# A change to a kernel

A Trainium2 kernel in raw Bass. Each change is traced through the code before it is run; then its result is given, and at the end why.

## The inputs

From the reference program:

~~~python
D_MODEL = 1024
BATCH = 1
SEQ = 1024
DEPTH = 2
GRID_W = 64
CTX_LEN = 256
CONV_WIDTH = 512
CONV_K = 3
N_HEADS = 8
N_KV_HEADS = 2
GROUP = N_HEADS // N_KV_HEADS
HEAD_DIM = 64
ATTN_WIDTH = N_HEADS * HEAD_DIM
KV_WIDTH = N_KV_HEADS * HEAD_DIM
WINDOW = 128
BLOCK = 128
ROPE_THETA = 10000.0
ROPE_FREQS = HEAD_DIM // 4
EPS = 1e-6
NEG = -1e30
IN_COLS = 4 * CONV_WIDTH + 2 * ATTN_WIDTH + 2 * KV_WIDTH + 2 * D_MODEL
kernel_name = "hybrid_conv_swa_dit_block"
_drawn_inputs = setup_inputs
def setup_inputs(seed: int = 0) -> dict:
    key = jax.random.key(seed)
    ks = jax.random.split(key, 14)
    nrm = jax.random.normal
    f32 = jnp.float32
    return {
        "x": nrm(ks[0], (BATCH, SEQ, D_MODEL), f32),
        "c": nrm(ks[1], (BATCH, D_MODEL), f32),
        "ctx": nrm(ks[2], (BATCH, CTX_LEN, D_MODEL), f32),
        "c_ctx": nrm(ks[3], (D_MODEL,), f32),
        "norm_w": 1.0 + 0.02 * nrm(ks[4], (DEPTH, D_MODEL), f32),
        "w_mod": nrm(ks[5], (DEPTH, D_MODEL, 3 * D_MODEL), f32) * (0.5 * D_MODEL ** -0.5),
        "b_mod": 0.01 * nrm(ks[6], (DEPTH, 3 * D_MODEL), f32),
        "w_in": nrm(ks[7], (DEPTH, D_MODEL, IN_COLS), f32) * D_MODEL ** -0.5,
        "conv_w": nrm(ks[8], (DEPTH, CONV_K, CONV_WIDTH), f32) * CONV_K ** -0.5,
        "w_a_out": nrm(ks[9], (DEPTH, CONV_WIDTH, D_MODEL), f32) * CONV_WIDTH ** -0.5,
        "w_b_out": nrm(ks[10], (DEPTH, ATTN_WIDTH, D_MODEL), f32) * ATTN_WIDTH ** -0.5,
        "attn_sink": 0.5 * nrm(ks[11], (DEPTH, N_HEADS), f32),
        "w_o": nrm(ks[12], (DEPTH, D_MODEL, D_MODEL), f32) * D_MODEL ** -0.5,
        "final_norm_w": 1.0 + 0.02 * nrm(ks[13], (D_MODEL,), f32),
    }
def setup_inputs(seed=0):
    import zlib
    import numpy as np
    out = dict(_drawn_inputs(seed))
    spreads = {}
    factors = {'ctx': 5.613, 'norm_w': 7.302, 'b_mod': 6.476, 'attn_sink': 8.0, 'final_norm_w': 2.742}
    for name, (base, spread) in spreads.items():
        noise = np.random.default_rng([zlib.crc32(name.encode()), seed]).standard_normal(out[name].shape)
        drawn = base * np.exp(spread * noise) if base else spread * noise
        out[name] = __import__('jax').numpy.asarray(drawn.astype(out[name].dtype))
    for name, factor in factors.items():
        out[name] = (out[name] * factor).astype(out[name].dtype)
    return out
~~~

## The kernel

This version passes the check below. Parts that the changes do not touch are left out, as marked.

~~~python
import concourse.bass as bass
import numpy as np
from concourse import mybir
from contextlib import ExitStack
F32 = mybir.dt.float32
F32R = mybir.dt.float32r
BF16 = mybir.dt.bfloat16
ACT = mybir.ActivationFunctionType
ALU = mybir.AluOpType
AX = mybir.AxisListType
D, SEQ, CTX, DEPTH, GRID_W = 1024, 1024, 256, 2, 64
CONV, CONV_K, HEADS, KV_HEADS, HD = 512, 3, 8, 2, 64
ATT, BLK, EPS, NEG = HEADS * HD, 128, 1e-6, -1e30
SCALE = HD ** -0.5
P = 128
KT = D // P
CT = CONV // P
PAIRS = HEADS // 2
TOK = SEQ + CTX
C_B, C_C, C_U, C_Z = 0, CONV, 2 * CONV, 3 * CONV
C_Q = 4 * CONV
C_K = C_Q + ATT
C_V = C_K + KV_HEADS * HD
C_ZB = C_V + KV_HEADS * HD
C_GA = C_ZB + ATT
C_GB = C_GA + D
IN_COLS = C_GB + D
CH = 512
X_PARTS = 4
MODS = 3 * KT
MG = 2 * P
SHIFT_SCALE = 2 * D // MG
class Stream:
    def __init__(self, name, tokens, key0):
        self.name, self.T, self.key0 = name, tokens, key0
        self.chunks = [(o, min(CH, tokens - o)) for o in range(0, tokens, CH)]
        self.nch = len(self.chunks)
        self.blocks = tokens // BLK
        self.lat = name == "lat"
    def key_tiles(self, b):
        own = [k for k in (b - 1, b, b + 1) if 0 <= k < self.blocks] if self.lat else []
        return own + [SEQ // BLK + k for k in range(CTX // BLK)]
    def rounds(self, b):
        t = self.key_tiles(b)
        return [t[n:n + 2] for n in range(0, len(t), 2)]
    def round_of(self, b):
        return sum(len(self.rounds(n)) for n in range(b))
LAT = Stream("lat", SEQ, 0)
CTXS = Stream("ctx", CTX, SEQ)
SIDE_TILES = 3
LEAD, FIRST = 4, 10
# ... lines 52 to 55 left out
    at = first
# ... lines 57 to 64 left out
def early(st, b):
    return b >= 2 and len(st.rounds(b - 2)) > 2
def late(st, b):
    return b >= 1 and len(st.rounds(b - 1)) <= 2
def slots_done(parts):
    return [(t, c) for part in parts for t, c, k in part if k == KT - 1]
BODY = {"kv": [1, 1], "attn": [1] * 4, "mixb": [2, 2], "conv": [1] * 4, "mixa": [1, 1, 2] * 2,
        "wout": [1, 1]}
START = {"att_done": 1, "mod_part": 1, "exp_done": 1, "m_done": 1, "pt_copied": 1, "pt_done": 2, "qk_done": 1,
         "tap_done": 1, "slot_read": 1, "av_done": 1, "gb_out": 16}
class Phase:
    def __init__(self, kind, st, layer, base, tile0, slot0, round0, av0):
        self.kind, self.st, self.layer, self.base = kind, st, layer, base
        self.tile0, self.slot0, self.round0, self.av0 = tile0, slot0, round0, av0
def mod_groups(ph):
    if ph.kind != "conv" or ph.layer > 0:
        return 0, 0, 0
    first, layer = (0, 1) if ph.st is LAT else (SHIFT_SCALE, 0)
    return (MODS * P // MG - first) // CT, first, layer
def lows(r):
    return r - r // 3, r // 3
def make_phases():
    order = [("load", CTXS, 0), ("stat", CTXS, 0), ("mod", None, 0)]
    for layer in range(DEPTH):
        last = layer == DEPTH - 1
        for st in (CTXS, LAT):
            order.append(("norm", st, layer))
            if last and st is CTXS:
                order.append(("stat", LAT, layer))
            order.append(("kv", st, layer))
            if last and st is CTXS:
                continue
            order += [(k, st, layer) for k in ("attn", "mixb", "conv", "mixa", "msplit")]
            if not last and st is CTXS:
                order += [("load", LAT, layer), ("stat", LAT, layer)]
            elif not last:
                order += [("mod", None, layer + 1), ("stat", CTXS, layer + 1)]
            order.append(("wout", st, layer))
    order.append(("final", LAT, DEPTH))
    count, out = {k: v for k, v in START.items() if k not in ("slot_read", "av_done", "gb_out")}, []
    tile = slot = rnd = av = 0
    for kind, st, layer in order:
        out.append(Phase(kind, st, layer, dict(count), tile, slot, rnd, av))
        n = st.nch if st else 0
        tiles = slots = rounds = avs = 0
        gain = {}
        if kind == "mod":
            gain = {"mod_done": 1}
            if layer == 0:
                gain.update({"row_ready": SHIFT_SCALE, "row_copied": SHIFT_SCALE,
                             "row_turned": SHIFT_SCALE, "modv_ready": 1})
        elif kind == "load":
            gain = {"xt_mm": 2 * st.blocks, "xt_copied": 2 * st.blocks}
        elif kind == "stat":
            gain = {"sum_done": n, "rms_ready": n, "rstd_ready": n}
        elif kind in ("norm", "final"):
            gain = {}
            if kind == "final":
                gain = {"sum_done": n, "rms_ready": n, "rstd_ready": n}
            else:
                gain.update({"hn_ready": KT * n, "hf_ready": KT * n, "hh_ready": KT * n, "hl_pool": lows(KT * n)[0],
                             "hl_dve": lows(KT * n)[1]})
                if st.lat:
                    gain["x_spilled"] = 16
        elif kind == "kv":
            tiles, slots, rounds = 2, 2 * n, n
# ... lines 131 to 166 left out
        if kind in ("kv", "attn") and st.lat:
# ... lines 168 to 176 left out
def hybrid_block(nc, x, c, ctx, c_ctx, norm_w, w_mod, b_mod, w_in, conv_w, w_a_out, w_b_out,
                 attn_sink, w_o, final_norm_w, cos_t, sin_t, out):
    phases, n_tiles, counters = make_phases()
    stack = ExitStack()
    with stack:
        def sb(name, shape, dt=F32):
            return stack.enter_context(nc.sbuf_tensor(name, shape, dt))
        def zone(*sets):
            made = {}
            for n, tensors in enumerate(sets):
                with ExitStack() as z:
                    for name, shape, dt in tensors:
                        if n == len(sets) - 1:
                            made[name] = sb(name, shape, dt)
                        else:
                            made[name] = z.enter_context(nc.sbuf_tensor(name, shape, dt))
            return made
# ... lines 194 to 197 left out
        ones = sb("ones", [P, P])
# ... lines 199 to 201 left out
        V_NW = 2 * KT
        V_BM = V_NW + DEPTH * KT
        V_CW = V_BM + DEPTH * MODS
        V_FN = V_CW + DEPTH * CONV_K * CT
        V_ALL = V_FN + KT
# ... lines 207 to 264 left out
        acc = {"lat": z4["acc_lat"], "ctx": acc_ctx}
# ... lines 266 to 269 left out
        x_keep = nc.dram_tensor("x_keep", (P, KT, SEQ), F32).ap()
        gb_keep = nc.dram_tensor("gb_keep", (KT, P, SEQ), F32).ap()
        pp = stack.enter_context(nc.psum_tensor("pp", [P, 2, CH], F32))
        pS = stack.enter_context(nc.psum_tensor("pS", [P, 3 * CH], F32))
        pT = stack.enter_context(nc.psum_tensor("pT", [P, 2, CH], F32))
        pO = stack.enter_context(nc.psum_tensor("pO", [P, CH], F32))
        def new_sem(name):
            return stack.enter_context(nc.semaphore(name))
        sem = {n: new_sem(n) for n in counters}
# ... lines 279 to 290 left out
        def count(i, per, first):
            if type(i) is int:
                return max(i * per + first, 0)
            assert first > 0
            return i * per + first
        def at(name, ph, more=0, i=0, per=0):
            return count(i, per, ph.base.get(name, 0) + more)
        def slots_at(ph, s, i=0, per=0):
            return count(i, per, ph.slot0 + s + 1)
        def bank(ph, s):
            return (ph.slot0 + s) % 2
        def reads_at(ph, s, i=0, per=0):
            return count(i, per // 2, (ph.slot0 + s) // 2 + 1 + START["slot_read"])
        def before(ph, kind, of):
            return sum(of(p) for p in phases[:phases.index(ph)] if p.kind == kind)
        def after(ph, kind, st):
            return next(p for p in phases[phases.index(ph):] if (p.kind, p.st) == (kind, st))
        def gb_used(ph):
            return before(ph, "attn", lambda p: PAIRS * p.st.nch)
        def av_turn(ph):
            r = ph.st.round_of(ph.st.blocks)
            assert r % 2 == 0 and ph.av0 % 2 == 0 and ph.slot0 % 2 == 0 and ph.tile0 % 2 == 0
            return r
        def x_made(ph):
            made = next(p for p in phases if (p.kind, p.st, p.layer) == ("wout", LAT, ph.layer - 1))
            return (made.slot0 + KT * made.st.nch) // 2 + START["slot_read"]
        def s_of(ph):
            return 0 if ph.st.lat else 1
        def by_pair(eng, turn):
            with eng.Fori(0, KV_HEADS) as g:
                with eng.Fori(0, PAIRS // KV_HEADS) as j:
                    turn(g * (PAIRS // KV_HEADS) + j, g)
        @block.sync
        def _(sp):
            def load_tile(ph, j, src, i=0, per=0):
                n = ph.tile0 + j
                sp.wait_ge(sem["w_lo"], count(i, per, n - 1))
                dst = raw[:, n % 2, :].rearrange("p (k n) -> p k n", k=src.shape[1])
                sp.dma_start(dst, src).then_inc(raw_in[n % 2], 16)
            place_reg = sp.alloc_register("place")
            def place(value, size):
                sp.reg_mov(place_reg, value * (4 * size))
                return value
            def cols(w, layer, col, n=P):
                if type(col) is not int:
                    place(col, 1)
                return w[layer][:, :, bass.ds(col, n)]
# ... lines 338 to 342 left out
                sp.dma_start(vec_rows[rows:rows + r.shape[0], :], r).then_inc(vec_in, 16)
                rows += r.shape[0]
            assert rows == V_ALL
            sp.dma_start(sink[:], attn_sink.rearrange("(a l) h -> a (l h)", a=1)
                         .to_broadcast([P, DEPTH * HEADS])).then_inc(tab_in, 16)
            sp.dma_start(cos_s[:], cos_t).then_inc(tab_in, 16)
            sp.dma_start(sin_s[:], sin_t).then_inc(tab_in, 16)
            for ph in phases:
                L, st = ph.layer, ph.st
                if ph.kind == "mod":
                    for g in range(SHIFT_SCALE if L == 0 else 0):
                        sp.wait_ge(sem["row_ready"], at("row_ready", ph, g - 3))
                        sp.dma_start(wm[:, g % 4], w_mod_v[L][:, :, g * MG:(g + 1) * MG])\
                            .then_inc(wm_in[g % 4], 16)
                elif ph.kind == "load":
                    src = (x[0] if st.lat else ctx[0]).rearrange("(b p) n -> b p n", p=P)
                    if st.lat:
                        for j in range(2):
                            load_tile(after(ph, "wout", CTXS), j, cols(w_o_v, L, j * P))
                    sp.wait_ge(vec_mm, 1)
                    sp.wait_ge(sem["y_lo"], at("y_lo", ph))
                    sp.wait_ge(sem["row_ready"], at("row_ready", ph))
                    for b in range(st.blocks):
                        if b == 1:
# ... lines 367 to 398 left out
                elif ph.kind == "conv":
                    G, g0, ML = mod_groups(ph)
                    with sp.Fori(0, CT) as i:
                        for j, col in enumerate((C_C, C_U, C_Z, C_B)):
# ... lines 403 to 406 left out
                            src = cols(w_mod_v, ML, i * (G * MG) + (g0 + q) * MG, MG)
                            sp.wait_ge(sem["row_ready"], at("row_ready", ph, q, i, G))
                            if q == 0:
                                for s in (-2, -1):
# ... lines 411 to 463 left out
            def low_part(n, i=0, per=0):
                pool.wait_ge(sem["w_hi"], count(i, per, n + 1))
                pool.wait_ge(sem["w_lo"], count(i, per, n))
                pool.tensor_tensor(wL[:, n % 2, :], raw[:, n % 2, :], wH[:, n % 2, :].bitcast(F32),
                                   ALU.subtract).then_inc(sem["w_lo"], 1)
            def rope_sin(ph, n, i=0, per=0):
                off, w = ph.st.chunks[n]
                pool.wait_ge(sem["rope_shuf"], at("rope_shuf", ph, n + 1, i, per))
                pool.tensor_tensor(rsh[:, 0:w], rsh[:, 0:w], sin_s[:, off:off + w], ALU.mult)\
                    .then_inc(sem["rope_sin"], 1)
# ... lines 474 to 495 left out
                    def pool_pair(i, g, ph=ph, st=st, n=n):
                        rope_sin(ph, 0, i, n)
                        low_part(ph.tile0 + 2, i, 4)
                        for c_ in range(1, n):
                            rope_sin(ph, c_, i, n)
                        for b, parts in enumerate(fills(st)):
                            for t, c_ in slots_done(parts):
                                if c_ == n - 1:
                                    low_part(ph.tile0 + 3 + t, i, 4)
# ... lines 505 to 514 left out
        def _(act):
            def high_part(ph, j, i=0):
                n, body = ph.tile0 + j + 2, BODY[ph.kind]
                if j >= 0:
                    act.wait_ge(sem["mm_done"],
                                slots_at(ph, sum(body[:j + 1]) * ph.st.nch - 1, i, sum(body) * ph.st.nch))
                act.wait_ge(raw_in[n % 2], count(i, len(body) // 2 * 16, 16 * (n // 2 + 1)))
                act.activation(wH[:, n % 2, :], raw[:, n % 2, :], ACT.Copy)\
                    .then_inc(sem["w_hi"], 1)
            def square(ph, r, k, c_, i=0, per=0):
                st = ph.st
                off, w = st.chunks[c_]
                act.wait_ge(sem["sq_added"], at("sq_added", ph, r - 1, i, per))
                act.activation(sq[:, r % 2, 0:w], x_st[st.name][:, k, off:off + w], ACT.Square)\
                    .then_inc(sem["sq_ready"], 1)
            act.preload_act_table(ACT.Exp)
            act.wait_ge(vec_ready, 1)
            act.activation(silu_t[:], vec[:, 0:2 * KT], ACT.Tanh, scale=0.5).then_inc(silu_tanh, 1)
            first_kv = next(p for p in phases if p.kind == "kv")
            for ph in phases:
                L, st, n = ph.layer, ph.st, ph.st.nch if ph.st else 0
                if ph.kind == "mod":
                    for g in range(SHIFT_SCALE if L == 0 else 0):
                        act.wait_ge(sem["row_ready"], at("row_ready", ph, g + 1))
                        act.wait_ge(sem["row_turned"], at("row_turned", ph, g - 1))
                        act.activation(mrow0[:, g % 2], pS[0:2, (g % 2) * CH:(g % 2) * CH + MG],
                                       ACT.Copy).then_inc(sem["row_copied"], 1)
                    if L == 0:
                        high_part(first_kv, -2)
                        high_part(first_kv, -1)
                elif ph.kind == "load":
                    for b in range(st.blocks):
                        act.wait_ge(sem["xt_copied"], at("xt_copied", ph, 2 * (b + 1)))
                        act.wait_ge(sem["sq_added"], at("sq_added", ph, b))
                        act.activation(sq_block, x_st[st.name][:, :, b * P:(b + 1) * P],
                                       ACT.Square).then_inc(sem["sq_ready"], 1)
                elif ph.kind == "stat":
                    act.preload_act_table(ACT.Sqrt)
                    for c_, (off, w) in enumerate(st.chunks):
                        act.wait_ge(sem["sum_done"], at("sum_done", ph, c_ + 1))
                        act.activation(acc[st.name][:, off:off + w], pS[:, c_ * CH:c_ * CH + w],
                                       ACT.Sqrt, bias=eps[:, 0:1], scale=1.0 / D)\
                            .then_inc(sem["rms_ready"], 1)
                    act.preload_act_table(ACT.Exp)
                elif ph.kind == "norm":
                    act.wait_ge(sem["mm_done"], slots_at(ph, -1))
                    for r, (c_, k) in enumerate((c_, k) for c_ in range(n) for k in range(KT)):
                        off, w = st.chunks[c_]
                        act.wait_ge(sem["hn_ready"], at("hn_ready", ph, r + 1))
                        h = hn[:, r % 4, 0:w]
# ... lines 565 to 570 left out
                elif ph.kind == "final":
                    act.preload_act_table(ACT.Sqrt)
                    for c_ in range(n):
                        rows = slice(c_ * CH // P, (c_ + 1) * CH // P)
                        act.wait_ge(sem["sum_done"], at("sum_done", ph, c_ + 1))
                        act.activation(rstd[:, rows], pS[:, c_ * CH:c_ * CH + CH // P], ACT.Sqrt,
                                       bias=eps[:, 0:1], scale=1.0 / D)\
                            .then_inc(sem["rms_ready"], 1)
                    for b in range(SEQ // P):
                        act.wait_ge(sem["rstd_ready"], at("rstd_ready", ph, b * P // CH + 1))
                        act.wait_ge(sem["pt_done"], at("pt_done", ph, 2 * b + 1))
                        act.wait_ge(out_sent[b % 4], 16 * (b // 4))
# ... lines 583 to 585 left out
                    def v_high(c_, ph=ph, st=st):
                        off, w = st.chunks[c_]
                        act.wait_ge(sem["pt_done"], at("pt_done", ph, c_ + 1))
                        t0, nt = (st.key0 + off) // BLK, w // BLK
                        act.activation(v_all[:, t0:t0 + nt, :, 0:HD],
                                       pT[:, (ph.round0 + c_) % 2, 0:w]
                                       .rearrange("p (t g d) -> p t g d", t=nt, g=KV_HEADS),
                                       ACT.Copy).then_inc(sem["pt_hi"], 1)
# ... lines 594 to 623 left out
                elif ph.kind == "attn":
                    nb, R, steps = st.blocks, av_turn(ph), fills(st)
                    act.wait_ge(sem["x_spilled"], at("x_spilled", ph))
                    def act_pair(i, g, ph=ph, st=st, n=n, nb=nb, R=R, steps=steps):
                        def take_q(c_):
                            off, w = st.chunks[c_]
                            act.wait_ge(sem["mm_done"], slots_at(ph, c_, i, 4 * n))
                            free = "rope_out" if st.lat else "stack_lo"
                            act.wait_ge(sem[free], at(free, ph, c_, i, n))
                            act.activation(rraw[:, 0:w], pp[:, bank(ph, c_), 0:w], ACT.Copy)\
                                .then_inc(slot_read[bank(ph, c_)], 1)
                        def stack_q(c_):
                            off, w = st.chunks[c_]
                            if st.lat:
                                act.wait_ge(sem["rope_out"], at("rope_out", ph, c_ + 1, i, n))
                            else:
                                act.wait_ge(slot_read[bank(ph, c_)], reads_at(ph, c_, i, 4 * n))
                            act.wait_ge(sem["qk_done"], at("qk_done", ph, 0, i, nb))
                            r = rout if st.lat else rraw
                            act.activation(q_st[0:HD, 0, off:off + w], r[0:HD, 0:w], ACT.Copy)
                            act.activation(q_st[HD:P, 1, off:off + w], r[HD:P, 0:w], ACT.Copy)\
                                .then_inc(sem["stack_hi"], 1)
                        def pt_high(b, r):
                            rr = st.round_of(b) + r
                            w = len(st.rounds(b)[r]) * 2 * BLK
                            act.wait_ge(sem["pt_done"], at("pt_done", ph, rr + 1, i, R))
                            act.wait_ge(av_done[rr % 2],
                                        count(i, R // 2, START["av_done"] + ph.av0 // 2 + rr // 2))
                            act.activation(ptH[:, rr % 2, 0:w], pT[:, (ph.round0 + rr) % 2, 0:w],
                                           ACT.Copy).then_inc(sem["pt_hi"], 1)
# ... lines 654 to 675 left out
                        def take_out(o):
                            rr = st.round_of(o + 1) - 1
                            act.wait_ge(av_done[rr % 2], count(
                                i, R // 2, START["av_done"] + ph.av0 // 2 + rr // 2 + 1))
                            act.wait_ge(sem["att_done"], at("att_done", ph, o, i, nb))
                            act.activation(o_half[:], pO[HD:P, 0:2 * BLK], ACT.Copy)\
                                .then_inc(sem["att_half"], 1)
# ... lines 683 to 687 left out
                        for b, parts in enumerate(steps):
# ... lines 689 to 693 left out
                            if b < nb:
# ... lines 695 to 699 left out
                                W = len(st.key_tiles(b)) * BLK
# ... lines 701 to 725 left out
                elif ph.kind == "conv":
                    G = mod_groups(ph)[0]
                    def copy_row(q, i, ph=ph, st=st, G=G):
                        if q < G:
                            act.wait_ge(sem["row_ready"], at("row_ready", ph, q + 1, i, G))
                            act.wait_ge(sem["row_turned"], at("row_turned", ph, 0, i, 1))
                            act.activation(mrow[st.name][:, q], pS[0:2, q * CH:q * CH + MG],
                                           ACT.Copy).then_inc(sem["row_copied"], 1)
                    act.wait_ge(sem["mm_done"], slots_at(ph, -1))
                    act.wait_ge(sem["y_lo"], at("y_lo", ph))
# ... lines 736 to 783 left out
                    def wout_turn(i, more=True, ph=ph, n=n):
                        for j in range(2):
                            for c_ in range(n):
                                act.wait_ge(slot_read[bank(ph, j * n + c_)],
                                            reads_at(ph, j * n + c_, i, 2 * n))
                                square(ph, j * n + c_, i * 2 + j, c_, i, 2 * n)
                            if more:
                                high_part(ph, j, i)
# ... lines 792 to 799 left out
        def _(dve):
            def rope(ph, n, s, i=0, turn=0, slots=0):
                off, w = ph.st.chunks[n]
                dve.wait_ge(sem["stack_lo"], at("stack_lo", ph, n, i, turn))
                dve.wait_ge(slot_read[bank(ph, s)], reads_at(ph, s, i, slots))
                dve.tensor_tensor(rout[:, 0:w], rraw[:, 0:w], cos_s[:, off:off + w], ALU.mult)\
                    .then_inc(sem["rope_cos"], 1)
                dve.stream_shuffle(rsh[:, 0:w], rraw[:, 0:w], list(range(16, 32)) + list(range(16)))\
                    .then_inc(sem["rope_shuf"], 1)
                dve.wait_ge(sem["rope_cos"], at("rope_cos", ph, n + 1, i, turn))
                dve.wait_ge(sem["rope_sin"], at("rope_sin", ph, n + 1, i, turn))
                dve.tensor_tensor(rout[:, 0:w], rout[:, 0:w], rsh[:, 0:w], ALU.add)\
                    .then_inc(sem["rope_out"], 1)
            def low_part(ph, j, i=0, per=0):
                if ph.st is CTXS:
                    n = ph.tile0 + j + 2
                    dve.wait_ge(sem["w_hi"], count(i, per, n + 1))
                    dve.wait_ge(sem["w_lo"], count(i, per, n))
                    dve.tensor_tensor(wL[:, n % 2, :], raw[:, n % 2, :],
                                      wH[:, n % 2, :].bitcast(F32), ALU.subtract)\
                        .then_inc(sem["w_lo"], 1)
            def add_square(ph, r, c_, i=0, per=0):
                off, w = ph.st.chunks[c_]
                a = acc[ph.st.name][:, off:off + w]
                dve.wait_ge(sem["sq_ready"], at("sq_ready", ph, r + 1, i, per))
                dve.wait_ge(sem["sq_added"], at("sq_added", ph, r, i, per))
                dve.tensor_tensor(a, a, sq[:, r % 2, 0:w], ALU.add).then_inc(sem["sq_added"], 1)
            dve.wait_ge(vec_mm, 1)
            dve.tensor_copy(vec[:], pO[:, 0:V_ALL]).then_inc(vec_ready, 1)
            dve.wait_ge(tab_in, 48)
            dve.tensor_scalar(nsink[:], sink[:], -1.0, None, ALU.mult).then_inc(nsink_ready, 1)
            dve.wait_ge(vec_ready, 1)
            dve.wait_ge(silu_tanh, 1)
            dve.scalar_tensor_tensor(
                out=silu_c[:].rearrange("p (k s) -> p s k", s=2),
                in0=silu_t[:].rearrange("p (s k) -> p s k", s=2), scalar=1.0,
                in1=vec[:, 0:2 * KT].rearrange("p (s k) -> p s k", s=2),
                op0=ALU.add, op1=ALU.mult).then_inc(silu_ready, 1)
            dve.wait_ge(nsink_ready, 1)
            for ph in phases:
                L, st, n = ph.layer, ph.st, ph.st.nch if ph.st else 0
                s_ = s_of(ph) if st else 0
                if ph.kind == "mod":
                    if L == 0:
                        dve.wait_ge(sem["row_turned"], at("row_turned", ph, SHIFT_SCALE))
                        for s in range(2):
                            last = dve.scalar_tensor_tensor(
                                out=modv[:, L, 0:2 * KT, s],
                                in0=pO[:, 0:4 * KT].rearrange("p (t s) -> p t s", s=2)[:, :, s],
                                scalar=0.5, in1=vec[:, V_BM:V_BM + 2 * KT],
                                op0=ALU.mult, op1=ALU.add)
                        last.then_inc(sem["modv_ready"], 1)
                        dve.wait_ge(sem["modv_ready"], at("modv_ready", ph, 1))
                    dve.wait_ge(sem["mod_part"], at("mod_part", ph))
                    for s in range(2):
# ... lines 855 to 864 left out
                    def sum_squares(b, ph=ph, st=st):
                        dve.wait_ge(sem["sq_ready"], at("sq_ready", ph, b + 1))
                        dve.tensor_reduce(acc[st.name][:, b * P:(b + 1) * P],
                                          sq_block.rearrange("p k t -> p t k"), AX.X, ALU.add)\
                            .then_inc(sem["sq_added"], 1)
# ... lines 870 to 879 left out
                elif ph.kind == "stat":
                    rms = acc[st.name]
                    for c_, (off, w) in enumerate(st.chunks):
                        dve.wait_ge(sem["rms_ready"], at("rms_ready", ph, c_ + 1))
                        dve.reciprocal(rms[:, off:off + w], rms[:, off:off + w])\
                            .then_inc(sem["rstd_ready"], 1)
                elif ph.kind == "norm":
                    src, rms = x_st[st.name], acc[st.name]
                    def h_low(r, ph=ph):
                        off, w = ph.st.chunks[r // KT]
                        h = hH[:, r % KT, off:off + w].bitcast(F32)
                        dve.wait_ge(sem["hh_ready"], at("hh_ready", ph, r + 1))
                        dve.tensor_tensor(hL[:, r % KT, off:off + w], hn[:, r % 4, 0:w], h,
                                          ALU.subtract).then_inc(sem["hl_dve"], 1)
# ... lines 894 to 906 left out
                elif ph.kind == "final":
                    for c_ in range(n):
                        rows = slice(c_ * CH // P, (c_ + 1) * CH // P)
                        dve.wait_ge(sem["rms_ready"], at("rms_ready", ph, c_ + 1))
                        dve.reciprocal(rstd[:, rows], rstd[:, rows]).then_inc(sem["rstd_ready"], 1)
                    for b in range(SEQ // P):
                        dve.wait_ge(sem["rstd_ready"], at("rstd_ready", ph, b * P // CH + 1))
                        dve.wait_ge(sem["pt_done"], at("pt_done", ph, 2 * b + 2))
                        dve.wait_ge(out_sent[b % 4], 16 * (b // 4))
                        dve.tensor_scalar(o_rows[:, b % 4, CH:D], pT[:, (ph.round0 + 1) % 2, :],
                                          rstd[:, b:b + 1], None, ALU.mult).then_inc(out_right, 1)
                elif ph.kind == "kv":
                    low_part(ph, 0)
# ... lines 920 to 941 left out
                elif ph.kind == "attn":
                    nb, R, steps = st.blocks, av_turn(ph), fills(st)
                    def dve_pair(i, g, ph=ph, L=L, st=st, n=n, nb=nb, R=R, steps=steps):
# ... lines 945 to 948 left out
                        dve.tensor_scalar(v_cur[:, mine], v_all[:, mine, g, :].bitcast(F32), 1.0,
                                          None, ALU.mult).then_inc(sem["vcur_ready"], 1)
                        def q_chunk(c_):
                            off, w = st.chunks[c_]
                            if st.lat:
                                rope(ph, c_, c_, i, n, 4 * n)
                                dve.wait_ge(sem["rope_out"], at("rope_out", ph, c_ + 1, i, n))
                            r = rout if st.lat else rraw
                            dve.wait_ge(sem["stack_hi"], at("stack_hi", ph, c_ + 1, i, n))
                            dve.tensor_tensor(q_st[HD:P, 0, off:off + w], r[0:HD, 0:w],
                                              q_st[0:HD, 0, off:off + w].bitcast(F32), ALU.subtract)
                            dve.tensor_tensor(q_st[0:HD, 1, off:off + w], r[HD:P, 0:w],
                                              q_st[HD:P, 1, off:off + w].bitcast(F32), ALU.subtract)\
                                .then_inc(sem["stack_lo"], 1)
                        def pt_low(b, r):
                            rr = st.round_of(b) + r
                            w = len(st.rounds(b)[r]) * 2 * BLK
                            dve.wait_ge(sem["pt_hi"], at("pt_hi", ph, rr + 1, i, R))
                            dve.tensor_tensor(ptL[:, rr % 2, 0:w], pT[:, (ph.round0 + rr) % 2, 0:w],
                                              ptH[:, rr % 2, 0:w].bitcast(F32), ALU.subtract)\
                                .then_inc(sem["pt_copied"], 1)
                        def side_slot(t, c_):
                            if t == 0:
                                gate_z(c_)
                            if c_ == n - 1:
                                low_part(ph, 1 + t, i, 4)
                        def gate_z(c_):
                            off, w = st.chunks[c_]
                            dve.wait_ge(sem["gate_tanh"], at("gate_tanh", ph, c_ + 1, i, n))
                            dve.scalar_tensor_tensor(out=szb[:, off:off + w],
                                                     in0=gst[:, c_ % 2, 0:w],
                                                     scalar=1.0, in1=pp[:, bank(ph, n + c_), 0:w],
                                                     op0=ALU.add, op1=ALU.mult)\
                                .then_inc(slot_read[bank(ph, n + c_)], 1)
                        def add_halves(o):
                            q = slice(o * BLK, (o + 1) * BLK)
                            y = yb[st.name]
                            dve.wait_ge(sem["att_half"], at("att_half", ph, o + 1, i, nb))
                            dve.tensor_tensor(y[0:HD, i, q], pO[0:HD, 0:BLK], o_half[:, 0:BLK],
                                              ALU.add)
                            dve.tensor_tensor(y[HD:P, i, q], pO[0:HD, BLK:2 * BLK],
                                              o_half[:, BLK:2 * BLK], ALU.add)\
                                .then_inc(sem["att_done"], 1)
                        q_chunk(0)
                        low_part(ph, 0, i, 4)
                        for b, parts in enumerate(steps):
                            rounds = len(st.rounds(b - 1)) if b else 0
                            par = b % 2
                            if b < nb:
                                W = len(st.key_tiles(b)) * BLK
# ... lines 999 to 1071 left out
                elif ph.kind == "conv":
# ... lines 1073 to 1079 left out
                    with dve.Fori(0, CT) as i:
# ... lines 1081 to 1130 left out
                        if G:
                            dve.wait_ge(sem["row_turned"], at("row_turned", ph, 1, i, 1))
                            for s in range(2):
                                last = dve.scalar_tensor_tensor(
# ... lines 1135 to 1171 left out
                elif ph.kind == "wout":
                    dve.memset(acc[st.name][:, 0:st.T], 0.0).then_inc(sem["acc_zero"], 1)
                    dve.wait_ge(sem["acc_zero"], at("acc_zero", ph, 1))
                    dve.wait_ge(sem["mod_part"], at("mod_part", ph))
                    gates = modv[:, L].rearrange("p t s -> p (t s)")
                    with dve.Fori(0, KT // 2) as i:
                        for j in range(2):
                            for c_, (off, w) in enumerate(st.chunks):
# ... lines 1180 to 1190 left out
                                if L == DEPTH - 1:
                                    dve.tensor_scalar(xe, xe, vec[:, bass.ds(i * 2 + (V_FN + j), 1)],
                                                      None, ALU.mult).then_inc(sem["out_scaled"], 1)
                            low_part(ph, j, i, 2)
        @block.tensor
        def _(pe):
            def k_step(ph, j, s, c_, k, kts, a_hi, a_lo, e=0):
                off, w = ph.st.chunks[c_]
                wb = (ph.tile0 + j) % 2
                col = (k * (KT // kts) + e) * P
                o = pp[:, bank(ph, s), 0:w]
                hi, lo = wH[:, wb, col:col + P], wL[:, wb, col:col + P]
                ah, al = a_hi[:, k, off:off + w], a_lo[:, k, off:off + w]
                pe.matmul(o, hi, ah, start=(k == 0), stop=False)
                pe.matmul(o, hi, al, start=False, stop=False)
                return pe.matmul(o, lo, ah, start=False, stop=(k == kts - 1))
            def open_slot(ph, s, i=0, per=0):
                pe.wait_ge(slot_read[bank(ph, s - 2)], reads_at(ph, s - 2, i, per))
            def open_tile(ph, j, i=0, per=0):
                pe.wait_ge(sem["w_lo"], count(i, per, ph.tile0 + j + 1))
            def project(ph, j, s0, a_hi, a_lo, kts=KT, outs=1, i=0, tiles=0, slots=0, ready=None,
                        first=0):
                open_tile(ph, j, i, tiles)
# ... lines 1214 to 1224 left out
            def score_pieces(st, b, h):
                tiles = st.key_tiles(b)
                pieces, masks = [], []
                for t, kb in enumerate(tiles):
                    col = (h * len(tiles) + t) * BLK
                    if pieces and col % CH and pieces[-1][1] + pieces[-1][2] == kb * BLK:
                        pieces[-1][2] += BLK
                    else:
                        pieces.append([col, kb * BLK, BLK])
                    if st.lat and kb < st.blocks and kb != b:
                        masks.append((col, mask_prev if kb < b else mask_next))
                return pieces, masks
            pe.wait_ge(const_ready, 10)
            pe.wait_ge(vec_in, 16 * 6)
            pe.transpose(pO[:, 0:V_ALL], vec_rows[:], ident[0:V_ALL, 0:V_ALL]).then_inc(vec_mm, 1)
            pe.wait_ge(silu_ready, 1)
            for ph in phases:
                L, st, n = ph.layer, ph.st, ph.st.nch if ph.st else 0
                if ph.kind == "mod":
                    def turn_row(g, ph=ph):
                        pe.wait_ge(sem["row_copied"], at("row_copied", ph, g + 1))
                        for h in range(2):
                            last = pe.matmul(pO[:, 4 * g + 2 * h:4 * g + 2 * h + 2],
                                             mrow0[:, g % 2, h * P:(h + 1) * P],
                                             ident[0:2, 0:2], start=True, stop=True)
                        last.then_inc(sem["row_turned"], 1)
                    pe.wait_ge(sem["rms_ready"], at("rms_ready", ph))
                    for g in range(SHIFT_SCALE if L == 0 else 0):
                        pe.wait_ge(wm_in[g % 4], 16 * (g // 4 + 1))
                        pe.wait_ge(sem["row_copied"], at("row_copied", ph, g - 1))
                        for k in range(KT):
                            last = pe.matmul(pS[0:2, (g % 2) * CH:(g % 2) * CH + MG],
                                             silu_c[:, 2 * k:2 * k + 2], wm[:, g % 4, k, :],
                                             start=(k == 0), stop=(k == KT - 1))
                        last.then_inc(sem["row_ready"], 1)
                        if g:
                            turn_row(g - 1)
                    if L == 0:
                        turn_row(SHIFT_SCALE - 1)
                elif ph.kind == "load":
                    earlier = before(ph, "load", lambda p: p.st.blocks // 2)
                    pe.wait_ge(sem["pt_copied"], at("pt_copied", ph))
                    for b in range(st.blocks):
                        pe.wait_ge(xr_in[b % 2], 16 * (earlier + b // 2 + 1))
                        for h in range(2):
                            pe.wait_ge(sem["xt_copied"], at("xt_copied", ph, 2 * b + h - 1))
                            for k in range(4):
# ... lines 1272 to 1275 left out
                elif ph.kind in ("stat", "final"):
                    pe.wait_ge(sem["exp_done"], at("exp_done", ph))
                    pe.wait_ge(sem["row_copied"], at("row_copied", ph))
                    pe.wait_ge(sem["mod_part"], at("mod_part", ph))
                    pe.wait_ge(sem["rms_ready"], at("rms_ready", ph))
                    made = next(p for p in reversed(phases[:phases.index(ph)])
                                if p.kind in ("load", "wout") and p.st is st)
                    pe.wait_ge(sem["sq_added"], at("sq_added", made, st.blocks if made.kind == "load"
                                                   else KT * n))
                    if ph.kind == "stat":
                        for c_, (off, w) in enumerate(st.chunks):
                            pe.matmul(pS[:, c_ * CH:c_ * CH + w], ones[:],
                                      acc[st.name][:, off:off + w],
                                      start=True, stop=True).then_inc(sem["sum_done"], 1)
                    else:
                        for c_ in range(n):
                            for t in range(CH // P):
                                tok = c_ * CH + t * P
                                last = pe.matmul(pS[:, c_ * CH + t:c_ * CH + t + 1],
                                                 acc[st.name][:, tok:tok + P], ones[:, 0:1],
                                                 start=True, stop=True)
                            last.then_inc(sem["sum_done"], 1)
# ... lines 1298 to 1328 left out
                elif ph.kind == "attn":
                    nb, R, steps = st.blocks, av_turn(ph), fills(st)
                    def pe_pair(i, g, ph=ph, st=st, n=n, nb=nb, R=R, steps=steps):
                        project(ph, 0, 0, hH, hL, i=i, tiles=4, slots=4 * n)
                        def side(part):
                            for t, c_, k in part:
                                s = (t + 1) * n + c_
                                if c_ == 0 and k == 0:
                                    open_tile(ph, t + 1, i, 4)
                                if k == 0:
                                    open_slot(ph, s, i, 4 * n)
                                last = k_step(ph, t + 1, s, c_, k, KT, hH, hL)
                                if k == KT - 1:
                                    last.then_inc(sem["mm_done"], 1)
                        def scores(b):
                            pe.wait_ge(sem["stack_lo"], at("stack_lo", ph, b * BLK // CH + 1, i, n))
                            pe.wait_ge(sem["exp_done"], at("exp_done", ph, 2 * b, i, 2 * nb))
                            for h in range(2):
# ... lines 1347 to 1358 left out
                        def turn_round(b, r):
                            rr = st.round_of(b) + r
                            pe.wait_ge(sem["pt_copied"], at("pt_copied", ph, rr - 1, i, R))
                            for t in range(len(st.rounds(b)[r])):
                                for h in range(2):
                                    key = (2 * r + t) * BLK
                                    last = pe.transpose(
                                        pT[:, (ph.round0 + rr) % 2,
                                           (2 * t + h) * BLK:(2 * t + h + 1) * BLK],
                                        prob[:, b % 2, h, key:key + BLK], ident[:])
                            last.then_inc(sem["pt_done"], 1)
# ... lines 1370 to 1410 left out
                elif ph.kind == "conv":
                    G = mod_groups(ph)[0]
# ... lines 1413 to 1415 left out
                    with pe.Fori(0, CT) as i:
                        for j in range(4):
                            project(ph, j, j * n, hH, hL, i=i, tiles=4, slots=4 * n)
                            if j < G:
                                pe.wait_ge(sem["wmt_in"], at("wmt_in", ph, 16 * (j + 1), i, 16 * G))
                                pe.wait_ge(sem["row_copied"],
                                           at("row_copied", ph, j + 1 - G, i, G))
                                for k in range(KT):
                                    last = pe.matmul(pS[0:2, j * CH:j * CH + MG],
                                                     silu_c[:, 2 * k:2 * k + 2], wmt[:, k, :],
                                                     start=(k == 0), stop=(k == KT - 1))
                                last.then_inc(sem["row_ready"], 1)
                        if G:
                            pe.wait_ge(sem["row_copied"], at("row_copied", ph, G, i, G))
                            pe.wait_ge(sem["mod_part"], at("mod_part", ph, 0, i, 1))
                            for t in range(2 * G):
                                last = pe.matmul(
                                    pO[:, 2 * t:2 * t + 2],
                                    mrow[st.name][:, t // 2, t % 2 * P:(t % 2 + 1) * P],
                                    ident[0:2, 0:2], start=True, stop=True)
                            last.then_inc(sem["row_turned"], 1)
                elif ph.kind == "mixa":
                    pe.wait_ge(sem["y_lo"], at("y_lo", ph))
# ... lines 1439 to 1450 left out
def rope_tables():
    freqs = HD // 4
    p, t = np.arange(P)[:, None], np.arange(SEQ)[None, :]
    inv_freq = (10000.0 ** (-np.arange(freqs, dtype=np.float32) / freqs)).astype(np.float32)
    place = np.where((p // 32) % 2 == 0, t // GRID_W, t % GRID_W).astype(np.float32)
    ang = place * inv_freq[p % freqs]
    sign = np.where((p // freqs) % 2 == 0, -1.0, 1.0).astype(np.float32)
    return np.cos(ang).astype(np.float32), (np.sin(ang) * sign).astype(np.float32)
_INS = ["x", "c", "ctx", "c_ctx", "norm_w", "w_mod", "b_mod", "w_in", "conv_w", "w_a_out",
        "w_b_out", "attn_sink", "w_o", "final_norm_w"]
def kernel(**inputs):
# ... lines 1462 to 1467 left out
    args = [nc.dram_tensor(n, a.shape, mybir.dt.from_np(a.dtype), kind="ExternalInput").ap()
            for n, a in arrays.items()]
    out = nc.dram_tensor("out", (1, SEQ, D), F32, kind="ExternalOutput").ap()
# ... lines 1471 to 1474 left out
~~~

## The check

Each version is built for the chip and then run in the instruction-level simulator with its race detector on. The run must end, and the outputs must be finite and agree with the reference within bounds. A version can fail by a data race, a semaphore race, a deadlock, NaN or inf, wrong values, a read of memory that it has not written, or a refusal by the build. The simulator fills memory that was never written with NaN and refuses most reads of bytes that still belong to an earlier tile.

## Change 1, to the kernel above

~~~diff
--- before.py
+++ after.py
@@ -30,6 +30,7 @@
 MODS = 3 * KT
 MG = 2 * P
 SHIFT_SCALE = 2 * D // MG
+ROWS = {"rows_a": range(SHIFT_SCALE - 2), "rows_b": range(SHIFT_SCALE - 2, SHIFT_SCALE)}
 class Stream:
     def __init__(self, name, tokens, key0):
         self.name, self.T, self.key0 = name, tokens, key0
@@ -84,7 +85,8 @@
 def lows(r):
     return r - r // 3, r // 3
 def make_phases():
-    order = [("load", CTXS, 0), ("stat", CTXS, 0), ("mod", None, 0)]
+    order = [("load", CTXS, 0), ("rows_a", None, 0), ("stat", CTXS, 0), ("rows_b", None, 0),
+             ("mod", None, 0)]
     for layer in range(DEPTH):
         last = layer == DEPTH - 1
         for st in (CTXS, LAT):
@@ -111,8 +113,9 @@
         if kind == "mod":
             gain = {"mod_done": 1}
             if layer == 0:
-                gain.update({"row_ready": SHIFT_SCALE, "row_copied": SHIFT_SCALE,
-                             "row_turned": SHIFT_SCALE, "modv_ready": 1})
+                gain["modv_ready"] = 1
+        elif kind in ROWS:
+            gain = dict.fromkeys(("row_ready", "row_copied", "row_turned"), len(ROWS[kind]))
         elif kind == "load":
             gain = {"xt_mm": 2 * st.blocks, "xt_copied": 2 * st.blocks}
         elif kind == "stat":
@@ -314,6 +317,10 @@
         def x_made(ph):
             made = next(p for p in phases if (p.kind, p.st, p.layer) == ("wout", LAT, ph.layer - 1))
             return (made.slot0 + KT * made.st.nch) // 2 + START["slot_read"]
+        rows_a = next(p for p in phases if p.kind == "rows_a")
+        def sums(st, c_):
+            bank_ = c_ if st.lat else 2
+            return pS[:, bank_ * CH:(bank_ + 1) * CH]
         def s_of(ph):
             return 0 if ph.st.lat else 1
         def by_pair(eng, turn):
@@ -349,9 +356,9 @@
             sp.dma_start(sin_s[:], sin_t).then_inc(tab_in, 16)
             for ph in phases:
                 L, st = ph.layer, ph.st
-                if ph.kind == "mod":
-                    for g in range(SHIFT_SCALE if L == 0 else 0):
-                        sp.wait_ge(sem["row_ready"], at("row_ready", ph, g - 3))
+                if ph.kind in ROWS:
+                    for g in ROWS[ph.kind]:
+                        sp.wait_ge(sem["row_ready"], at("row_ready", rows_a, g - 3))
                         sp.dma_start(wm[:, g % 4], w_mod_v[L][:, :, g * MG:(g + 1) * MG])\
                             .then_inc(wm_in[g % 4], 16)
                 elif ph.kind == "load":
@@ -533,13 +540,13 @@
             first_kv = next(p for p in phases if p.kind == "kv")
             for ph in phases:
                 L, st, n = ph.layer, ph.st, ph.st.nch if ph.st else 0
-                if ph.kind == "mod":
-                    for g in range(SHIFT_SCALE if L == 0 else 0):
-                        act.wait_ge(sem["row_ready"], at("row_ready", ph, g + 1))
-                        act.wait_ge(sem["row_turned"], at("row_turned", ph, g - 1))
+                if ph.kind in ROWS:
+                    for g in ROWS[ph.kind]:
+                        act.wait_ge(sem["row_ready"], at("row_ready", rows_a, g + 1))
+                        act.wait_ge(sem["row_turned"], at("row_turned", rows_a, g - 1))
                         act.activation(mrow0[:, g % 2], pS[0:2, (g % 2) * CH:(g % 2) * CH + MG],
                                        ACT.Copy).then_inc(sem["row_copied"], 1)
-                    if L == 0:
+                    if ph.kind == "rows_b":
                         high_part(first_kv, -2)
                         high_part(first_kv, -1)
                 elif ph.kind == "load":
@@ -552,7 +559,7 @@
                     act.preload_act_table(ACT.Sqrt)
                     for c_, (off, w) in enumerate(st.chunks):
                         act.wait_ge(sem["sum_done"], at("sum_done", ph, c_ + 1))
-                        act.activation(acc[st.name][:, off:off + w], pS[:, c_ * CH:c_ * CH + w],
+                        act.activation(acc[st.name][:, off:off + w], sums(st, c_)[:, 0:w],
                                        ACT.Sqrt, bias=eps[:, 0:1], scale=1.0 / D)\
                             .then_inc(sem["rms_ready"], 1)
                     act.preload_act_table(ACT.Exp)
@@ -1240,18 +1247,17 @@
             pe.wait_ge(silu_ready, 1)
             for ph in phases:
                 L, st, n = ph.layer, ph.st, ph.st.nch if ph.st else 0
-                if ph.kind == "mod":
-                    def turn_row(g, ph=ph):
-                        pe.wait_ge(sem["row_copied"], at("row_copied", ph, g + 1))
+                if ph.kind in ROWS:
+                    def turn_row(g):
+                        pe.wait_ge(sem["row_copied"], at("row_copied", rows_a, g + 1))
                         for h in range(2):
                             last = pe.matmul(pO[:, 4 * g + 2 * h:4 * g + 2 * h + 2],
                                              mrow0[:, g % 2, h * P:(h + 1) * P],
                                              ident[0:2, 0:2], start=True, stop=True)
                         last.then_inc(sem["row_turned"], 1)
-                    pe.wait_ge(sem["rms_ready"], at("rms_ready", ph))
-                    for g in range(SHIFT_SCALE if L == 0 else 0):
+                    for g in ROWS[ph.kind]:
                         pe.wait_ge(wm_in[g % 4], 16 * (g // 4 + 1))
-                        pe.wait_ge(sem["row_copied"], at("row_copied", ph, g - 1))
+                        pe.wait_ge(sem["row_copied"], at("row_copied", rows_a, g - 1))
                         for k in range(KT):
                             last = pe.matmul(pS[0:2, (g % 2) * CH:(g % 2) * CH + MG],
                                              silu_c[:, 2 * k:2 * k + 2], wm[:, g % 4, k, :],
@@ -1259,7 +1265,7 @@
                         last.then_inc(sem["row_ready"], 1)
                         if g:
                             turn_row(g - 1)
-                    if L == 0:
+                    if ph.kind == "rows_b":
                         turn_row(SHIFT_SCALE - 1)
                 elif ph.kind == "load":
                     earlier = before(ph, "load", lambda p: p.st.blocks // 2)
@@ -1284,7 +1290,7 @@
                                                    else KT * n))
                     if ph.kind == "stat":
                         for c_, (off, w) in enumerate(st.chunks):
-                            pe.matmul(pS[:, c_ * CH:c_ * CH + w], ones[:],
+                            pe.matmul(sums(st, c_)[:, 0:w], ones[:],
                                       acc[st.name][:, off:off + w],
                                       start=True, stop=True).then_inc(sem["sum_done"], 1)
                     else:
~~~

### Trace

1. The hunks, in order.
- `ROWS`: SHIFT_SCALE = 2·1024/256 = 8, so rows_a is 0..5 and rows_b is 6, 7.
- `order`: load CTX, rows_a, stat CTX, rows_b, mod.
- Gains: `mod` at layer 0 keeps `mod_done` and `modv_ready`. The gains of `row_ready`, `row_copied` and `row_turned` move to the rows phases, 6 then 2.
- `rows_a` becomes a phase handle, and `sums(st, c_)` picks pS bank c_ for lat and bank 2 for ctx.
- SP: loads of `wm[:, g % 4]` move to the rows kinds, based on rows_a.
- ACT: `mrow0` copies move likewise, and the two `high_part(first_kv, ..)` calls go to rows_b.
- ACT stat reads `sums`.
- PE: row matmuls and `turn_row` move, and the `rms_ready` wait is removed.
- PE stat writes `sums`.

2. SP side: is a `wm` slot overwritten too early? The wait is `at("row_ready", rows_a, g - 3)` with base 0. For g = 0 the count clamps to 0. For g = 4 it is 1, so group 0 has finished with slot 0. For g = 6 it is 3, group 2 done, slot 2. For g = 7 it is 4, group 3 done, slot 3. PE waits `wm_in[g % 4]` for 16·(g//4+1): 16 for g = 0 and 32 for g = 6 and 7. Each slot gets exactly two loads, and the second is issued only after the first was consumed, so no two loads share a semaphore in flight.

3. PE and ACT rows across the split. PE g = 0 writes bank 0 and increments `row_ready` to 1. ACT waits 1, copies, and `row_copied` becomes 1. PE g = 2 waits `row_copied` ≥ 1 before reusing bank 0. PE g = 5 waits ≥ 4, then runs `turn_row(4)`, which waits ≥ 5. ACT g = 5 waits `row_ready` ≥ 6 and `row_turned` ≥ 4; turns 0..3 have released mrow0 slot 1. In rows_b, PE g = 6 waits `row_copied` ≥ 5, then `turn_row(5)` waits ≥ 6. g = 7 waits ≥ 6, `turn_row(6)` waits ≥ 7, and the closing `turn_row(7)` waits ≥ 8. ACT g = 6 needs turned ≥ 5, and turn 4 was issued in rows_a. ACT g = 7 needs ≥ 6, given by turn 5. All these counts can be met, and the total of `row_turned` after rows_b is 8.

4. The stat in the middle. PE waits `row_copied` at its base, 6, which ACT reaches before its own stat. `rms_ready` is at base. `sq_added` comes from the DVE load phase, which precedes the DVE mod block. PE then writes 256 columns of bank 2 and raises `sum_done`, and ACT reads them.

5. Does removing `pe.wait_ge(sem["rms_ready"], ...)` expose a PSUM collision? The Trainium skill's PSUM page says two engines on one bank and quadrant collide even at disjoint columns. ACT reads columns 1024..1279, bank 2. The rows_b matmuls write columns 0..255 and 512..767, banks 0 and 1. `turn_row` writes pO. The banks differ, so the removed wait guarded nothing that remains here.

6. Bank 2 at the later ctx stat (layer 1): lat conv at layer 0 has G = 12//4 = 3 and uses banks 0..2 for rows. PE's stat waits `row_copied` at its base, which includes those copies, and `exp_done`, which covers the score readers in attention. After it, lat scores may reach 2·5·128 = 1280 columns, including bank 2. The layer-1 norm consumes `rstd_ready`, itself after `rms_ready`, before any projection that those scores need. `scores` is partly left out, but the printed norm and project chain orders this.

7. pO: the first turn now comes before the ctx stat. `pe.wait_ge(silu_ready, 1)` precedes every phase, and silu follows `vec_ready`, so the DVE copy of `pO[:, 0:V_ALL]` is finished. Turned columns 0..31 persist through stat, which writes pS only.

8. The consumer of the turned rows is DVE's mod block, which has no hunk:
`dve.wait_ge(sem["row_turned"], at("row_turned", ph, SHIFT_SCALE))`.
Here `ph` is the `mod` phase, not `rows_a`. `at` returns `ph.base.get(name, 0) + more`. What is that base now? `Phase(..., dict(count), ...)` takes a copy of the counts accumulated by earlier phases. Formerly `mod` itself carried the gain, so the base was 0 and the wait was for 8. Now rows_a and rows_b come earlier in `order`, with gains 6 and 2. The line that folds `gain` into `count` is left out of make_phases, but every phase base relies on that fold, including the 6 used in step 4. Base is therefore 8 and the wait asks for 16.

9. Can `row_turned` reach 16 by another route? PE's remaining printed increments are in conv, one per trip of `Fori(0, CT)` when G is nonzero: 4 for ctx and 4 for lat at layer 0. Numerically 8 + 4 + 4 = 16, but those come after norm, kv and attn. PE must first pass ctx kv and attn, whose `open_tile` waits `w_lo`. DVE supplies `low_part(ph, 0)` for ctx, which makes the first attn tile, in its kv phase, after the mod block. `low_part` itself is printed with the ctx test, so that share of tiles belongs to DVE. DVE is in-order on its stream and sits at the mod wait. PE cannot reach conv, so `row_turned` stays at 8 and DVE waits for 16: a closed cycle.

10. Could another wait fail earlier? Step 3's counts are all met, step 4's stat is fed by DVE's load block, and DVE's own stat reciprocal precedes mod. `modv_ready` has base 0 and would be reached only after the stuck wait. Nothing new needs space beyond Python names, and `sums` slices stay within the 1536 columns of pS. Operands are the same kinds as before: matmul into one bank, and ACT reading PSUM.

11. Weighing: bank separation and slot reuse hold. The stale base in DVE's unchanged wait is certain on every schedule and stops the kernel before the first norm completes. The forecast is a hang, with DVE at `row_turned` ≥ 16 while the value stands at 8.

Verdict before the run: it deadlocks (chance of passing: 3 in 100).

### Result

The version deadlocked.

~~~text
DeadlockException: Deadlock detected!
simulate(): machine quiescent with 31 timeline(s) still parked — deadlock:
  core 0 I-126: parked on SemWait { wait: SyncWait { sync_type: semaphore, id: 146, ant_name: Some("w_lo"), wait_mode: sem_ge_reg, wait_value: None, wait_reg: Some("SP_tmp_123") }, receive_overhead_ns: 0 }
  core 0 I-1416: parked on SemWait { wait: SyncWait { sync_type: semaphore, id: 111, ant_name: Some("hn_ready"), wait_mode: sem_ge_imm, wait_value: Some(1), wait_reg: None }, receive_overhead_ns: 8 }
  core 0 I-3476: parked on SemWait { wait: SyncWait { sync_type: semaphore, id: 135, ant_name: Some("row_turned"), wait_mode: sem_ge_imm, wait_value: Some(16), wait_reg: None }, receive_overhead_ns: 7 }
[cut]
~~~

## Trying a fix

Step 8 found this fault, and step 9 the closed cycle: I-3476 is parked on `row_turned` with `wait_value: Some(16)`. The repair must make DVE's threshold the eight turns of both row phases, so the wait can count from `rows_a`. The message is cut after I-3476.

~~~diff
--- before.py
+++ after.py
@@ -849,5 +849,5 @@
                 if ph.kind == "mod":
                     if L == 0:
-                        dve.wait_ge(sem["row_turned"], at("row_turned", ph, SHIFT_SCALE))
+                        dve.wait_ge(sem["row_turned"], at("row_turned", rows_a, SHIFT_SCALE))
                         for s in range(2):
                             last = dve.scalar_tensor_tensor(
~~~

The base of `rows_a` is 0, so DVE waits for 8, which `turn_row(7)` supplies before PE needs anything from the mod block. The conv waits keep bases that include all eight turns. No space is added. The remaining risk is a left-out line that still counts from `mod`, or an overlap between `mrow0` and a buffer that DVE reads in the load phase, now that rows start before the ctx stat. The printed counts agree, so passing is likely. Chance of passing: 87 in 100.

The patched version passed the check.

The run confirms that a threshold of 8 lets DVE through and that no second fault lay behind it; the patched version was not run on a chip. The patch cures the fault: DVE still reads `pO` only after all eight turns, and no overlap or part of the change is given up. It does not prove the removed `rms_ready` wait or the move to bank 2 separately, since no run tested either alone.

## Why change 1 failed

The rule comes from the code's own `ph.base.get(name, 0) + more`: a base already holds every gain of the earlier phases, so an offset may add only what comes after that base. Before the change `mod` carried the gain itself, and its base of 0 made the offset right. A chip would be harmed too: the Trainium skill's page on debugging hangs lists an unsatisfiable set of semaphore waits as a cause of hangs.

The trace in hindsight. The forecast was right. Step 8 decided it, and step 9 showed why the later `conv` increments cannot rescue the wait. Step 8 relied on the left-out line that folds `gain` into `count`, and the printed threshold bears that reading out. Step 6 rested partly on left-out norm and `scores` lines. Its bank 2 question and step 5's removed `rms_ready` wait are not settled by the deadlock, but the patched version keeps both and passed in the simulator.

To carry over. When a semaphore's increments are moved from a phase into earlier phases, recompute every wait whose base comes from the old phase, including waits on engines that the diff leaves untouched: the base already contains the moved gain, so an added offset counts it twice.
